# A change to a kernel

A Trainium2 kernel in Tile. Each change is traced through the code before it is run; then its result is given, and at the end why.

## The inputs

From the reference program:

~~~python
D_MODEL = 1024
BATCH = 1
SEQ = 2048
DEPTH = 1
MLA_HEADS = 8
Q_LORA_RANK = 384
KV_LORA_RANK = 128
QK_NOPE_DIM = 64
QK_ROPE_DIM = 32
V_HEAD_DIM = 64
QK_HEAD_DIM = QK_NOPE_DIM + QK_ROPE_DIM
MLA_WIDTH = MLA_HEADS * V_HEAD_DIM
Q_BLOCK = 128
ROPE_THETA = 10000.0
SGU_GROUPS = 8
SGU_GROUP_DIM = 64
SGU_WIDTH = SGU_GROUPS * SGU_GROUP_DIM
CHUNK = 128
RMS_EPS = 1e-6
LN_EPS = 1e-5
DN_ALPHA = (2.0 * DEPTH) ** 0.25
DN_BETA = (8.0 * DEPTH) ** -0.25
IN_SPLITS = (Q_LORA_RANK, KV_LORA_RANK, QK_ROPE_DIM, MLA_WIDTH,
             SGU_WIDTH, SGU_WIDTH, SGU_WIDTH, D_MODEL, D_MODEL)
IN_WIDTH = sum(IN_SPLITS)
kernel_name = "hybrid_mla_sgu_gated_deepnorm"
_first_inputs = setup_inputs
_narrow_inputs = setup_inputs
~~~

The reference program's inputs, by name, type and shape:

~~~text
x: float32 [1, 2048, 1024]
positions: int32 [1, 2048]
w_in: float32 [1, 1024, 4640]
b_in: float32 [1, 4640]
g_q: float32 [1, 384]
w_uq: float32 [1, 384, 8, 96]
g_kv: float32 [1, 128]
w_ukv: float32 [1, 128, 8, 128]
w_oa: float32 [1, 512, 1024]
sgu_ln_g: float32 [1, 512]
sgu_ln_b: float32 [1, 512]
w_s: float32 [1, 8, 128, 128]
b_s: float32 [1, 8, 128]
w_ob: float32 [1, 512, 1024]
w_out: float32 [1, 1024, 1024]
ln_g: float32 [1, 1024]
ln_b: float32 [1, 1024]
~~~

## The kernel

This version passes the check below. Lines that stand in the diff are not repeated here, as marked.

~~~python
from contextlib import ExitStack
import numpy as np
import concourse.bass as bass
import concourse.tile as tile
from concourse import mybir
from concourse._compat import with_exitstack
F32 = mybir.dt.float32
F32R = mybir.dt.float32r
BF16 = mybir.dt.bfloat16
I32 = mybir.dt.int32
AF = mybir.ActivationFunctionType
ALU = mybir.AluOpType
AX = mybir.AxisListType
PSUM = bass.MemoryType.PSUM
DRAM = bass.MemoryType.DRAM
P = 128
S = 2048
D = 1024
KD = D // P
H = 8
QR, KVR = 384, 128
DN, DR, DV = 64, 32, 64
DH = DN + DR
LAT = QR + KVR + DR
W = 512
C = 512
NT = S // P
SCALE = DH ** -0.5
RMS_EPS = 1e-6
LN_EPS = 1e-5
ALPHA = 2.0 ** 0.25
NEG = -1.0e30
INV_FREQ = [float.fromhex(v) for v in (
    '0x1.0000000000000p+0', '0x1.1feb340000000p-1', '0x1.43d1360000000p-2',
    '0x1.6c310e0000000p-3', '0x1.99999a0000000p-4', '0x1.ccab860000000p-5',
    '0x1.030dc40000000p-5', '0x1.235a720000000p-6', '0x1.47ae140000000p-7',
    '0x1.7089380000000p-8', '0x1.9e7c6e0000000p-9', '0x1.d22a500000000p-10',
# ... lines 38 to 43 stand in the diff
                        wsT, bsT, w_ab, w_out, ln_g, ln_b, out):
    nc = tc.nc
    act, dve, pool, pe, sp = nc.scalar, nc.vector, nc.gpsimd, nc.tensor, nc.sync
    def split(src, hi, lo):
# ... lines 48 to 59 stand in the diff
    krd = dram.tile([2, DR, S], F32, name="krd")
    vd = dram.tile([H, P, NT, 2 * DV], F32, name="vd")
    otd = dram.tile([W, S], F32, name="otd")
    mxd = dram.tile([W, S], F32, name="mxd")
    gd = dram.tile([MT, P, S], F32, name="gd")
    rd = dram.tile([H, S], F32, name="rd")
    cp = ctx.enter_context(tc.tile_pool(name="cp", bufs=1))
    ident = cp.tile([P, P], F32, name="ident")
    dve.memset(ident, 0.0)
    pool.affine_select(out=ident, in_=ident, compare_op=ALU.not_equal, fill=1.0,
# ... lines 70 to 87 stand in the diff
    xs = xs_cm.__enter__()
    xT_v = xT.rearrange("(k p) s -> p k s", p=P)
    xt = {}
    def load_x(c):
        hi = xp.tile([P, KD, C], F32R, tag="xh", name=f"xh{c}")
        lo = xp.tile([P, KD, C], F32R, tag="xl", name=f"xl{c}")
        for k in range(0, KD, 2):
            st = xs.tile([P, 2, C], F32, tag="st", name="xst")
            sp.dma_start(st, xT_v[:, k:k + 2, c * C:(c + 1) * C])
            for j in range(2):
                split(st[:, j, :], hi[:, k + j, :], lo[:, k + j, :])
        xt[c] = (hi, lo)
    with ExitStack() as ph:
        wp = ph.enter_context(tc.tile_pool(name="p1w", bufs=1))
        wk = ph.enter_context(tc.tile_pool(name="p1k", bufs=2))
        ev = ph.enter_context(tc.tile_pool(name="p1e", bufs=3))
        ps_l = ph.enter_context(tc.tile_pool(name="p1l", bufs=2, space=PSUM))
        ps_t = ph.enter_context(tc.tile_pool(name="p1t", bufs=2, space=PSUM))
        ps_u = ph.enter_context(tc.tile_pool(name="p1u", bufs=2, space=PSUM))
        wlh = wp.tile([P, KD, LAT], F32R, name="wlh")
        wll = wp.tile([P, KD, LAT], F32R, name="wll")
        hi0 = xp.tile([P, KD, C], F32R, tag="xh", name="xh0")
        lo0 = xp.tile([P, KD, C], F32R, tag="xl", name="xl0")
        for k in range(0, KD, 2):
# ... lines 112 to 118 stand in the diff
        xt[0] = (hi0, lo0)
        blat = wp.tile([P, LAT], F32, name="blat")
        sp.dma_start(blat, b_lat.partition_broadcast(P))
        cc = wp.tile([P, NT, 16], F32, name="cc")
        sn = wp.tile([P, NT, 16], F32, name="sn")
        ns = wp.tile([P, NT, 16], F32, name="ns")
        posi = wp.tile([P, NT], I32, name="posi")
        sp.dma_start(posi, pos)
        fr = wp.tile([P, 16], F32, name="fr")
# ... lines 128 to 142 stand in the diff
            dve.scalar_tensor_tensor(ra, rb, -cst, ra, op0=ALU.mult, op1=ALU.add)
        PI = 3.1415925
        dve.tensor_scalar(ra, ra, PI, -PI, op0=ALU.min, op1=ALU.max)
        act.activation(sn, ra, AF.Sin)
        dve.tensor_scalar(rb, ra, -1.0, None, op0=ALU.mult)
        dve.tensor_tensor(rb, rb, ra, op=ALU.min)
        dve.tensor_scalar(rb, rb, float(np.pi / 2), None, op0=ALU.add)
        act.activation(cc, rb, AF.Sin)
        dve.tensor_scalar(ns, sn, -1.0, None, op0=ALU.mult)
        wqh = wp.tile([P, 3, H * DH], F32R, name="wqh")
        wql = wp.tile([P, 3, H * DH], F32R, name="wql")
        wkh = wp.tile([P, 2 * W], F32R, name="wkh")
        wkl = wp.tile([P, 2 * W], F32R, name="wkl")
        gq = wp.tile([P, 3], F32, name="gq")
        gk = wp.tile([P, 1], F32, name="gk")
        sp.dma_start(gq, g_q)
        sp.dma_start(gk, g_kv)
        for t in range(3):
            st = xs.tile([P, 2, C], F32, tag="st", name="uqs")
            v = st.rearrange("p a b -> p (a b)")[:, :H * DH]
            sp.dma_start(v, w_uq[:, t, :])
            dve.tensor_scalar(v, v, gq[:, t:t + 1], SCALE, op0=ALU.mult, op1=ALU.mult)
            split(v, wqh[:, t, :], wql[:, t, :])
        st = xs.tile([P, 2, C], F32, tag="st", name="uks")
        v = st.rearrange("p a b -> p (a b)")
        sp.dma_start(v, w_ukv)
        dve.tensor_scalar(v, v, gk, None, op0=ALU.mult)
        split(v, wkh, wkl)
        def rope(dst, src, t0, n, heads, nm):
            def tb(tab):
                a = tab[:, t0:t0 + n, :]
                if heads > 1:
                    a = a.to_broadcast([P, heads, 16])
                return a
# ... lines 177 to 249 stand in the diff
                for f in range(3):
                    mm3(ps[:, :256], (lh[:, f, tk], ll[:, f, tk]),
# ... lines 252 to 287 stand in the diff
        wp = ph.enter_context(tc.tile_pool(name="p2w", bufs=1))
        wk = ph.enter_context(tc.tile_pool(name="p2k", bufs=2))
        ps_a = ph.enter_context(tc.tile_pool(name="p2a", bufs=3, space=PSUM))
        ps_m = ph.enter_context(tc.tile_pool(name="p2m", bufs=2, space=PSUM))
        ps_t = ph.enter_context(tc.tile_pool(name="p2t", bufs=1, space=PSUM))
        wvh = wp.tile([P, KD, W], F32R, name="wvh")
        wvl = wp.tile([P, KD, W], F32R, name="wvl")
        for k in range(0, KD, 2):
            st = xs.tile([P, 2, W], F32, tag="st", name="wvs")
            sp.dma_start(st, w_v[:, k:k + 2, :])
            split(st, wvh[:, k:k + 2, :], wvl[:, k:k + 2, :])
        def bcast(src, nm):
            t = wp.tile([P, W], F32, name=nm)
            sp.dma_start(t, src.partition_broadcast(P))
            return t
        bv, sgg, sgb = bcast(b_v, "bv"), bcast(sg_g, "sgg"), bcast(sg_b, "sgb")
        bs = wp.tile([P, H], F32, name="bs")
        sp.dma_start(bs, bsT)
        wsh = wp.tile([P, H, P], F32R, name="wsh")
        wsl = wp.tile([P, H, P], F32R, name="wsl")
        st = xs.tile([P, 2, C], F32, tag="st", name="wsst")
        v = st.rearrange("p a (b d) -> p (a b) d", d=P)
        sp.dma_start(v, wsT)
        pool.affine_select(out=v, in_=v, compare_op=ALU.is_ge, fill=0.0, base=0,
                           pattern=[[0, H], [1, P]], channel_multiplier=-1)
        split(v, wsh, wsl)
        for c in (2, 3, 0, 1):
            if c == 0:
                load_x(0)
                load_x(1)
            xh, xl = xt[c]
            vh = wk.tile([P, 4, W], F32R, tag="vh", bufs=1, name="vh")
            vl = wk.tile([P, 4, W], F32R, tag="vl", bufs=1, name="vl")
            for t in range(4):
                tk = slice(t * P, (t + 1) * P)
                ps = ps_a.tile([P, W], F32, tag="a", name="psa")
                for k in range(KD):
                    mm3(ps, (xh[:, k, tk], xl[:, k, tk]), (wvh[:, k, :], wvl[:, k, :]),
                        k == 0, k == KD - 1)
                gv = wk.tile([P, W], F32, tag="gv", bufs=3, name="gv")
                dve.tensor_tensor(gv, ps, bv, op=ALU.add)
                act.activation(gv, gv, AF.Gelu_apprx_tanh)
                bst = wk.tile([P, 6], F32, tag="bst", name="bst")
                mv = wk.tile([P, 2], F32, tag="mv", name="mv")
                rs = wk.tile([P, 1], F32, tag="rs", name="rs")
                tm = wk.tile([P, 1], F32, tag="tm", name="tm")
                dve.bn_stats(bst, gv)
                dve.bn_aggr(mv, bst)
                rsqrt(rs, mv[:, 1:2], 1.0, LN_EPS, tm, half[:, :1])
                dve.tensor_scalar(gv, gv, mv[:, 0:1], rs, op0=ALU.subtract, op1=ALU.mult)
                dve.tensor_tensor(gv, gv, sgg, op=ALU.mult)
                dve.tensor_tensor(gv, gv, sgb, op=ALU.add)
                split(gv, vh[:, t, :], vl[:, t, :])
            um = wk.tile([P, 4, W], F32, tag="um", bufs=1, name="um")
            for g2 in range(4):
                pm = ps_m.tile([P, 2, 4, 64], F32, tag="m", name="psm")
                for e in range(2):
                    g = 2 * g2 + e
                    ds = slice(g * 64, (g + 1) * 64)
                    mm3(pm[:, e], (wsh[:, g, :], wsl[:, g, :]),
                        (vh[:, :, ds], vl[:, :, ds]), True, True)
# ... lines 349 to 355 stand in the diff
                    pe.transpose(pt[:, t * P:(t + 1) * P], um[:, t, m * P:(m + 1) * P], ident)
                mo = wk.tile([P, C], F32, tag="mo", name="mo")
                act.copy(mo, pt)
                sp.dma_start(mxd[m * P:(m + 1) * P, c * C:(c + 1) * C], mo)
# ... lines 360 to 366 stand in the diff
        ps_g = ph.enter_context(tc.tile_pool(name="p3G", bufs=2, space=PSUM))
        def gates():
            for cs2 in ((0, 1), (2, 3)):
# ... lines 370 to 376 stand in the diff
                    wl = fw.tile([P, KD, P], F32R, tag="fwl", name="fwl")
# ... lines 378 to 390 stand in the diff
            Vt = kp.tile([P, NT, 2 * DV], F32R, tag="V", name="V")
            for i, K in enumerate((Kh, Kl)):
                sp.dma_start(K[:DN, :].bitcast(F32), kd[h, i])
# ... lines 394 to 410 stand in the diff
                sts = []
                for i, (k0, n) in enumerate(tiles):
# ... lines 413 to 429 stand in the diff
                for i, (k0, n) in enumerate(tiles):
# ... lines 431 to 503 stand in the diff
        wol = wp.tile([P, KD, D], F32R, name="wol")
        lng = wp.tile([P, D], F32, name="lng")
        lnb = wp.tile([P, D], F32, name="lnb")
        def load_wout(k):
            st = wk.tile([P, 2, 4, P], F32, tag="wst", name="wost")
            v = st.rearrange("p a b c -> p (a b c)")
            sp.dma_start(v, w_out[:, k, :])
            split(v, woh[:, k, :], wol[:, k, :])
        for c in range(4):
            tok = slice(c * C, (c + 1) * C)
            yah = yp.tile([P, 4, C], F32R, tag="yah", name="yah")
            yal = yp.tile([P, 4, C], F32R, tag="yal", name="yal")
            ybh = yp.tile([P, 4, C], F32R, tag="ybh", name="ybh")
            ybl = yp.tile([P, 4, C], F32R, tag="ybl", name="ybl")
# ... lines 518 to 531 stand in the diff
                fs = slice(f * P, (f + 1) * P)
                o = wk.tile([P, C], F32, tag="o", name="o")
                z = wk.tile([P, C], F32, tag="z", name="z")
# ... lines 535 to 541 stand in the diff
                dve.tensor_tensor(o, o, z, op=ALU.mult)
                split(o, yah[:, f, :], yal[:, f, :])
            mh = yp.tile([P, KD, C], F32R, tag="mh", name="mh")
            ml = yp.tile([P, KD, C], F32R, tag="ml", name="ml")
            for m in range(8):
                st = wk.tile([P, 2, 4, P], F32, tag="wst", name="wabst")
                sp.dma_start(st, w_ab[m])
                wh = wk.tile([P, 2, 4, P], F32R, tag="wh", name="wabh")
                wl = wk.tile([P, 2, 4, P], F32R, tag="wl", name="wabl")
                split(st, wh, wl)
                ga = wk.tile([P, C], F32, tag="ga", name="ga")
# ... lines 553 to 568 stand in the diff
                    load_wout(m)
            if c == 0:
                sp.dma_start(lng, ln_g.partition_broadcast(P))
                sp.dma_start(lnb, ln_b.partition_broadcast(P))
            for t in range(4):
                tk = slice(t * P, (t + 1) * P)
                row = slice(c * C + t * P, c * C + (t + 1) * P)
                xr = wk.tile([P, D], F32, tag="xr", name="xr")
                sp.dma_start(xr, x[row, :])
                bst = wk.tile([P, 2, 6], F32, tag="bst", name="bst")
                for n in range(2):
                    ns_ = slice(n * 512, (n + 1) * 512)
                    po = ps_o.tile([P, 512], F32, tag="o", name="po4")
# ... lines 582 to 598 stand in the diff
    x = np.asarray(i["x"])[0]
    w = np.asarray(i["w_in"])[0]
    b = np.asarray(i["b_in"])[0]
    wk = w.reshape(KD, P, -1)
    za, u, v, zb, ga, gb = 544, 1056, 1568, 2080, 2592, 3616
    feat = [o + P * m for o, n in ((za, 4), (u, 4), (zb, 4), (ga, 8), (gb, 8)) for m in range(n)]
    a = {
        "xT": x.T, "x": x,
        "pos": np.asarray(i["positions"])[0].reshape(NT, P).T,
        "invf": np.array(INV_FREQ, dtype=np.float32),
        "w_lat": wk[:, :, :LAT].transpose(1, 0, 2),
        "b_lat": b[:LAT],
        "w_v": wk[:, :, v:v + W].transpose(1, 0, 2),
        "b_v": b[v:v + W],
        "w_feat": np.stack([wk[:, :, o:o + P].transpose(1, 0, 2) for o in feat]),
        "b_feat": np.stack([b[o:o + P] for o in feat], axis=1),
        "g_q": np.asarray(i["g_q"])[0].reshape(3, P).T,
        "g_kv": np.asarray(i["g_kv"])[0].reshape(P, 1),
        "sg_g": np.asarray(i["sgu_ln_g"])[0], "sg_b": np.asarray(i["sgu_ln_b"])[0],
        "wsT": np.asarray(i["w_s"])[0].transpose(2, 0, 1),
        "bsT": np.asarray(i["b_s"])[0].T,
        "w_out": np.asarray(i["w_out"])[0].reshape(KD, P, D).transpose(1, 0, 2),
        "ln_g": np.asarray(i["ln_g"])[0], "ln_b": np.asarray(i["ln_b"])[0],
    }
    uq = np.asarray(i["w_uq"])[0].reshape(3, P, H, DH).transpose(1, 0, 2, 3)
    a["w_uq"] = np.concatenate([uq[..., :DN].reshape(P, 3, H * DN), uq[..., DN:].reshape(P, 3, H * DR)], axis=2)
    uk = np.asarray(i["w_ukv"])[0]
    a["w_ukv"] = np.concatenate([uk[..., :DN].reshape(P, W), uk[..., DN:].reshape(P, W)], axis=1)
    ab = np.stack([np.asarray(i["w_oa"])[0], np.asarray(i["w_ob"])[0]]).reshape(2, 4, P, 8, P)
    a["w_ab"] = ab.transpose(3, 2, 0, 1, 4)
    return {k: c(v) for k, v in a.items()}
_INS = ["xT", "x", "pos", "invf", "w_lat", "b_lat", "w_v", "b_v", "w_feat", "b_feat",
        "g_q", "w_uq", "g_kv", "w_ukv", "sg_g", "sg_b", "wsT", "bsT", "w_ab", "w_out", "ln_g", "ln_b"]
def kernel(**inputs):
    import concourse.bacc as _bacc
    from concourse.bass_utils import run_bass_kernel_spmd as _run
    laid = _layout(inputs)
    nc = _bacc.Bacc("TRN2", target_bir_lowering=False, num_devices=1)
    arrays, args = {}, []
    for name in _INS:
        a = laid[name]
        arrays[f"in_{name}_dram"] = a
        args.append(nc.dram_tensor(f"in_{name}_dram", a.shape, mybir.dt.from_np(a.dtype), kind="ExternalInput").ap())
    args.append(nc.dram_tensor("out_0_dram", (S, D), F32, kind="ExternalOutput").ap())
    with tile.TileContext(nc) as tc:
        hybrid_layer_kernel(tc, *args)
    r = _run(nc, [arrays], core_ids=[0])
    return r.results[0]["out_0_dram"].reshape(1, S, D)
~~~

## The check

Each version is built for the chip and then run in the instruction-level simulator with its race detector on. The run must end, and the outputs must be finite and agree with the reference within bounds. A version can fail by a data race, a semaphore race, a deadlock, NaN or inf, wrong values, a read of memory that it has not written, or a refusal by the build. The simulator fills memory that was never written with NaN and refuses most reads of bytes that still belong to an earlier tile. Tile gives a tile its slot at its first write; tiles of one tag take their slots in the order in which the code first writes them, while other ready work may be reordered; a deadlock over slots is found when the kernel is built.

## Change 1, to the kernel above

~~~diff
--- before.py
+++ after.py
@@ -38,6 +38,8 @@
     '0x1.0624de0000000p-10', '0x1.26d42c0000000p-11', '0x1.4b96be0000000p-12',
     '0x1.74eea60000000p-13')]
 MT_ZA, MT_U, MT_ZB, MT_GA, MT_GB, MT = 0, 4, 8, 12, 20, 28
+MT_ORDER = [m for f in range(4) for m in (MT_U + f, MT_ZB + f, MT_ZA + f)] + list(range(MT_GA, MT))
+FILL = 1.3
 @with_exitstack
 def hybrid_layer_kernel(ctx, tc, xT, x, pos, invf, w_lat, b_lat, w_v, b_v,
                         w_feat, b_feat, g_q, w_uq, g_kv, w_ukv, sg_g, sg_b,
@@ -48,12 +50,18 @@
         act.copy(hi, src)
         dve.tensor_tensor(lo, src, hi.bitcast(F32), op=ALU.subtract)
     def mm3(ps, a, b, first, last):
-        pe.matmul(ps, a[0], b[0], start=first, stop=False)
-        pe.matmul(ps, a[0], b[1], start=False, stop=False)
-        pe.matmul(ps, a[1], b[0], start=False, stop=last)
+        mm(ps, a[0], b[0], start=first, stop=False)
+        mm(ps, a[0], b[1], start=False, stop=False)
+        mm(ps, a[1], b[0], start=False, stop=last)
     def rsqrt(dst, ssum, scale, eps, tmp, half):
         dve.tensor_scalar(tmp, ssum, scale, eps, op0=ALU.mult, op1=ALU.add)
         pool.tensor_tensor(dst, tmp, half, op=ALU.pow)
+    keep = [False]
+    def inorder(ins):
+        if keep[0]:
+            tc.keep_in_program_order(ins)
+    def mm(*args, **kw):
+        inorder(pe.matmul(*args, **kw))
     dram = ctx.enter_context(tc.tile_pool(name="dram", bufs=1, space=DRAM))
     qd = dram.tile([H, 2, DH, S], F32, name="qd")
     kd = dram.tile([H, 2, DN, S], F32, name="kd")
@@ -70,18 +78,16 @@
                        base=0, pattern=[[-1, P]], channel_multiplier=1)
     ident_b = cp.tile([P, P], BF16, name="ident_b")
     dve.tensor_copy(ident_b, ident)
-    maskf = cp.tile([P, P], F32, name="maskf")
-    dve.memset(maskf, 0.0)
-    pool.affine_select(out=maskf, in_=maskf, compare_op=ALU.is_ge, fill=NEG,
+    mask_b = cp.tile([P, P], BF16, name="mask_b")
+    dve.memset(mask_b, 0.0)
+    pool.affine_select(out=mask_b, in_=mask_b, compare_op=ALU.is_ge, fill=NEG,
                        base=0, pattern=[[-1, P]], channel_multiplier=1)
-    mask_b = cp.tile([P, P], BF16, name="mask_b")
-    dve.tensor_copy(mask_b, maskf)
-    half = cp.tile([P, 16], F32, name="half")
+    half = cp.tile([P, 2], F32, name="half")
     dve.memset(half, -0.5)
     bft = cp.tile([P, MT], F32, name="bft")
     sp.dma_start(bft, b_feat)
-    ls = cp.tile([P, H, NT, 4], F32, name="ls")
-    dve.memset(ls, 0.0)
+    bfh = cp.tile([P, MT], F32, name="bfh")
+    dve.tensor_scalar(bfh, bft, 0.5, None, op0=ALU.mult)
     xp_cm = tc.tile_pool(name="xp", bufs=2, side="right")
     xp = xp_cm.__enter__()
     xs_cm = tc.tile_pool(name="xs", bufs=3, side="right")
@@ -112,7 +118,7 @@
             st = xs.tile([P, 2, C], F32, tag="st", name="xst")
             sp.dma_start(st, xT_v[:, k:k + 2, 0:C])
             for j in range(2):
-                ws = wk.tile([P, LAT], F32, tag="lat", bufs=3, name="wst")
+                ws = wk.tile([P, LAT], F32, tag="lat", name="wst")
                 act.dma_start(ws, w_lat[:, k + j, :])
                 split(st[:, j, :], hi0[:, k + j, :], lo0[:, k + j, :])
                 split(ws, wlh[:, k + j, :], wll[:, k + j, :])
@@ -128,15 +134,14 @@
         sp.dma_start(fr, invf.partition_broadcast(P))
         posf = wp.tile([P, NT], F32, name="posf")
         dve.tensor_copy(posf, posi)
-        ra = wp.tile([P, NT, 16], F32, name="ra")
-        rb = wp.tile([P, NT, 16], F32, name="rb")
+        ra = wk.tile([P, NT, 16], F32, tag="qr", name="ra")
+        rb = wk.tile([P, NT, 16], F32, tag="qr", name="rb")
         dve.tensor_tensor(ra, posf.unsqueeze(2).to_broadcast([P, NT, 16]),
                           fr.unsqueeze(1).to_broadcast([P, NT, 16]), op=ALU.mult)
         MAGIC = 12582912.0
         dve.tensor_scalar(rb, ra, float(1.0 / (2.0 * np.pi)), MAGIC, op0=ALU.mult, op1=ALU.add)
         dve.tensor_scalar(rb, rb, -MAGIC, None, op0=ALU.add)
         C1 = 6.28125
-        C2 = float(np.float32(2.0 * np.pi - C1).view(np.uint32) & np.uint32(0xFFFFF000))
         C2 = float(np.uint32(np.float32(2.0 * np.pi - C1).view(np.uint32) & np.uint32(0xFFFFE000)).view(np.float32))
         C3 = float(np.float32(2.0 * np.pi - C1 - C2))
         for cst in (C1, C2, C3):
@@ -177,73 +182,65 @@
             m = n * heads
             s4 = src.rearrange("p m (a b) -> p m a b", a=2)
             d4 = dst.rearrange("p m (a b) -> p m a b", a=2)
-            t = wk.tile([P, m, 2, 16], F32, tag=f"rt{m}", name=nm)
+            t = wk.tile([P, m, 2, 16], F32, tag=f"rt{m}", bufs=1, name=nm)
             for a in range(2):
                 dve.tensor_tensor(d4[:, :, a, :], s4[:, :, a, :], tb(cc), op=ALU.mult)
                 dve.tensor_tensor(t[:, :, a, :], s4[:, :, 1 - a, :], tb(ns if a == 0 else sn), op=ALU.mult)
             dve.tensor_tensor(d4, d4, t, op=ALU.add)
-        lat_n = {}
-        krb = {}
-        def latent(c, t):
+        krs = {}
+        def latent(c, ts):
             xh, xl = xt[c]
-            tk = slice(t * P, (t + 1) * P)
-            lat = wk.tile([P, LAT], F32, tag="lat", bufs=3, name="lat")
-            for h2 in range(2):
+            pss = {}
+            for t in ts:
+                for h2 in range(2):
+                    pss[t, h2] = ps_l.tile([P, 272], F32, tag=f"l{h2}", name="psl")
+            order = ([(k, t, h2) for k in range(KD) for t in ts for h2 in range(2)] if len(ts) > 1
+                     else [(k, t, h2) for t in ts for h2 in range(2) for k in range(KD)])
+            for k, t, h2 in order:
+                tk = slice(t * P, (t + 1) * P)
                 cs = slice(h2 * 272, (h2 + 1) * 272)
-                ps = ps_l.tile([P, 272], F32, tag=f"l{h2}", name="psl")
-                for k in range(KD):
-                    mm3(ps, (xh[:, k, tk], xl[:, k, tk]),
-                        (wlh[:, k, cs], wll[:, k, cs]), k == 0, k == KD - 1)
-                dve.tensor_tensor(lat[:, cs], ps, blat[:, cs], op=ALU.add)
-            sq = wk.tile([P, QR], F32, tag="sq", name="sq")
-            ss = wk.tile([P, 2], F32, tag="ss", name="ss")
-            act.activation(sq, lat[:, :QR], AF.Square, scale=float(QR ** -0.5), accum_out=ss[:, 0:1])
-            act.activation(sq[:, :KVR], lat[:, QR:QR + KVR], AF.Square, scale=float(KVR ** -0.5), accum_out=ss[:, 1:2])
-            rs = wk.tile([P, 2], F32, tag="rs", name="rs")
-            rsqrt(rs, ss, 1.0, RMS_EPS, ss, half[:, :2])
-            cn = wk.tile([P, QR + KVR], F32, tag="cn", name="cn")
-            dve.tensor_scalar(cn[:, :QR], lat[:, :QR], rs[:, 0:1], None, op0=ALU.mult)
-            dve.tensor_scalar(cn[:, QR:], lat[:, QR:QR + KVR], rs[:, 1:2], None, op0=ALU.mult)
-            kr = wk.tile([P, 1, DR], F32, tag="kr", bufs=6, name="kr")
-            rope(kr, lat[:, QR + KVR:].unsqueeze(1), 4 * c + t, 1, 1, "krt")
-            lat_n[c, t] = (cn, kr)
-        def latent_T(c, t, lh, ll, psk):
-            cn, kr = lat_n.pop((c, t))
+                mm3(pss[t, h2], (xh[:, k, tk], xl[:, k, tk]),
+                    (wlh[:, k, cs], wll[:, k, cs]), k == 0, k == KD - 1)
+            res = []
+            for t in ts:
+                lat = wk.tile([P, LAT], F32, tag="lat", name="lat")
+                for h2 in range(2):
+                    cs = slice(h2 * 272, (h2 + 1) * 272)
+                    dve.tensor_tensor(lat[:, cs], pss[t, h2], blat[:, cs], op=ALU.add)
+                cn = wk.tile([P, QR + KVR], F32, tag="cn", name="cn")
+                ss = wk.tile([P, 2], F32, tag="ss", name="ss")
+                act.activation(cn[:, :QR], lat[:, :QR], AF.Square, scale=float(QR ** -0.5), accum_out=ss[:, 0:1])
+                act.activation(cn[:, QR:], lat[:, QR:QR + KVR], AF.Square, scale=float(KVR ** -0.5),
+                               accum_out=ss[:, 1:2])
+                rs = wk.tile([P, 2], F32, tag="rs", name="rs")
+                rsqrt(rs, ss, 1.0, RMS_EPS, ss, half[:, :2])
+                dve.tensor_scalar(cn[:, :QR], lat[:, :QR], rs[:, 0:1], None, op0=ALU.mult)
+                dve.tensor_scalar(cn[:, QR:], lat[:, QR:QR + KVR], rs[:, 1:2], None, op0=ALU.mult)
+                kr = wk.tile([P, 1, DR], F32, tag="kr", bufs=6, name="kr")
+                rope(kr, lat[:, QR + KVR:].unsqueeze(1), 4 * c + t, 1, 1, "krt")
+                krs[c, t] = kr
+                res.append(cn)
+            return res
+        def latent_T(t, cn, lh, ll):
             pt = ps_t.tile([P, 4, P], F32, tag="pt", name="pt")
             for f in range(4):
                 pe.transpose(pt[:, f, :], cn[:, f * P:(f + 1) * P], ident)
             tk = slice(t * P, (t + 1) * P)
             split(pt, lh[:, :, tk], ll[:, :, tk])
+        def evict(ps, rows, dst):
+            e = ev.tile([P, 2, C], F32R, tag="e", name="e")
+            split(ps, e[:rows, 0, :], e[:rows, 1, :])
+            n = rows // dst.shape[1]
+            for j in range(n):
+                r = slice(j * dst.shape[1], (j + 1) * dst.shape[1])
+                sp.dma_start(dst[j], e[r].bitcast(F32))
         def up(c, lh, ll):
-            t0 = c * C
-            tok = slice(t0, t0 + C)
-            def evict(ps, rows, dests, n=C):
-                hi = ev.tile([P, C], F32R, tag="eh", name="eh")
-                lo = ev.tile([P, C], F32R, tag="el", name="el")
-                split(ps, hi[:rows, :n], lo[:rows, :n])
-                for r0, r1, dst in dests:
-                    sp.dma_start(dst[0], hi[r0:r1, :n].bitcast(F32))
-                    sp.dma_start(dst[1], lo[r0:r1, :n].bitcast(F32))
+            tok = slice(c * C, (c + 1) * C)
             pk = ps_t.tile([DR, C], F32, tag="pt", name="pk")
             for t in range(4):
-                pe.transpose(pk[:, t * P:(t + 1) * P], krb[c, t][:, 0, :], ident)
-            evict(pk, DR, [(0, DR, (krd[0, :, tok], krd[1, :, tok]))])
-            for j in range(4):
-                ps = ps_u.tile([P, C], F32, tag="u", name="psk")
-                cs = slice(j * P, (j + 1) * P)
-                mm3(ps, (wkh[:, cs], wkl[:, cs]), (lh[:, 3, :], ll[:, 3, :]), True, True)
-                evict(ps, P, [(e * DN, (e + 1) * DN, (kd[2 * j + e, 0, :, tok], kd[2 * j + e, 1, :, tok]))
-                              for e in range(2)])
-            for t in range(4):
-                tk = slice(t * P, (t + 1) * P)
-                ps = ps_u.tile([P, C], F32, tag="u", name="psv")
-                mm3(ps, (lh[:, 3, tk], ll[:, 3, tk]), (wkh[:, W:], wkl[:, W:]), True, True)
-                vt = ev.tile([P, H, 2, DV], F32R, tag="vt", bufs=2, name="vt")
-                p3 = ps.rearrange("p (h d) -> p h d", h=H)
-                split(p3, vt[:, :, 0, :], vt[:, :, 1, :])
-                sp.dma_start(vd[:, :, 4 * c + t, :].rearrange("h p d -> p h d"),
-                             vt.rearrange("p h a d -> p h (a d)").bitcast(F32))
-            prs = [ps_t.tile([P, C], F32, tag="pt", name="pr") for _ in range(2)]
+                pe.transpose(pk[:, t * P:(t + 1) * P], krs[c, t][:, 0, :], ident)
+            evict(pk, DR, krd.unsqueeze(0)[:, :, :, tok].rearrange("e i r s -> e r i s"))
+            qrs = ev.tile([P, 2, 2, C], F32R, tag="qrs", bufs=1, name="qrs")
             for t in range(4):
                 tk = slice(t * P, (t + 1) * P)
                 ps = ps_u.tile([P, C], F32, tag="u", name="psr")
@@ -252,36 +249,47 @@
                         (wqh[:, f, W:], wql[:, f, W:]), f == 0, f == 2)
                 qr = wk.tile([P, H, DR], F32, tag="qr", name="qr")
                 rope(qr, ps[:, :256].rearrange("p (h d) -> p h d", h=H), 4 * c + t, 1, H, "qrt")
+                ps = ps_u.tile([P, C], F32, tag="u", name="psk")
+                cs = slice(t * P, (t + 1) * P)
+                mm3(ps, (wkh[:, cs], wkl[:, cs]), (lh[:, 3, :], ll[:, 3, :]), True, True)
+                evict(ps, P, kd[2 * t:2 * t + 2, :, :, tok].rearrange("e i r s -> e r i s"))
+                ps = ps_u.tile([P, C], F32, tag="u", name="psv")
+                mm3(ps, (lh[:, 3, tk], ll[:, 3, tk]), (wkh[:, W:], wkl[:, W:]), True, True)
+                e = ev.tile([P, 2, C], F32R, tag="e", name="ve")
+                vt = e.rearrange("p a b -> p (a b)").rearrange("p (h i d) -> p h i d", h=H, i=2)
+                split(ps.rearrange("p (h d) -> p h d", h=H), vt[:, :, 0, :], vt[:, :, 1, :])
+                sp.dma_start(vd[:, :, 4 * c + t, :].rearrange("h p d -> p h d"),
+                             vt.rearrange("p h i d -> p h (i d)").bitcast(F32))
                 q2 = qr.rearrange("p h d -> p (h d)")
+                pr = ps_t.tile([P, 2, P], F32, tag="pt", name="pr")
                 for e in range(2):
-                    pe.transpose(prs[e][:, tk], q2[:, e * P:(e + 1) * P], ident)
-            for e in range(2):
-                evict(prs[e], P, [(j * DR, (j + 1) * DR,
-                                   (qd[4 * e + j, 0, DN:, tok], qd[4 * e + j, 1, DN:, tok]))
-                                  for j in range(4)])
-            for j in range(4):
+                    pe.transpose(pr[:, e, :], q2[:, e * P:(e + 1) * P], ident)
+                split(pr, qrs[:, :, 0, tk], qrs[:, :, 1, tk])
                 ps = ps_u.tile([P, C], F32, tag="u", name="psq")
-                cs = slice(j * P, (j + 1) * P)
                 for f in range(3):
                     mm3(ps, (wqh[:, f, cs], wql[:, f, cs]), (lh[:, f, :], ll[:, f, :]), f == 0, f == 2)
-                evict(ps, P, [(e * DN, (e + 1) * DN, (qd[2 * j + e, 0, :DN, tok], qd[2 * j + e, 1, :DN, tok]))
-                              for e in range(2)])
-        pend = None
+                evict(ps, P, qd[2 * t:2 * t + 2, :, :DN, tok].rearrange("e i r s -> e r i s"))
+                if t < 3:
+                    yield
+            for h in range(H):
+                r = slice(h % 4 * DR, (h % 4 + 1) * DR)
+                sp.dma_start(qd[h, :, DN:, tok].rearrange("i r s -> r i s"), qrs[r, h // 4].bitcast(F32))
+            yield
+        pend = iter(())
         for c in range(4):
             if c > 0:
                 load_x(c)
-            lh = wk.tile([P, 4, C], F32R, tag="lh", bufs=1, name="lh")
-            ll = wk.tile([P, 4, C], F32R, tag="ll", bufs=1, name="ll")
-            for t in range(4):
-                latent(c, t)
-                krb[c, t] = lat_n[c, t][1]
-                if t > 0:
-                    latent_T(c, t - 1, lh, ll, None)
-                if t == 0 and pend is not None:
-                    up(*pend)
-            latent_T(c, 3, lh, ll, None)
-            pend = (c, lh, ll)
-        up(*pend)
+            lh = wk.tile([P, 4, C], F32R, tag="lh", name="lh")
+            ll = wk.tile([P, 4, C], F32R, tag="ll", name="ll")
+            for ts in ([(0, 1), (2,), (3,)] if c == 0 else [(0,), (1,), (2,), (3,)]):
+                cns = latent(c, ts)
+                for t in ts:
+                    next(pend, None)
+                for t, cn in zip(ts, cns):
+                    latent_T(t, cn, lh, ll)
+            pend = up(c, lh, ll)
+        for _ in pend:
+            pass
     fw_cm = tc.tile_pool(name="fw", bufs=2, side="right")
     fw = fw_cm.__enter__()
     with ExitStack() as ph:
@@ -349,7 +357,8 @@
                 for e in range(2):
                     g = 2 * g2 + e
                     ds = slice(g * 64, (g + 1) * 64)
-                    dve.tensor_scalar(um[:, :, ds], pm[:, e], bs[:, g:g + 1], None, op0=ALU.add)
+                    dve.tensor_scalar(um[:, :, ds], pm[:, e], bs[:, g:g + 1], 0.25,
+                                      op0=ALU.add, op1=ALU.mult)
             for m in range(4):
                 pt = ps_t.tile([P, C], F32, tag="t", name="ptu")
                 for t in range(4):
@@ -360,7 +369,7 @@
     with ExitStack() as ph:
         kp = ph.enter_context(tc.tile_pool(name="p3k", bufs=2))
         pp = ph.enter_context(tc.tile_pool(name="p3p", bufs=4))
-        sm = ph.enter_context(tc.tile_pool(name="p3s", bufs=4))
+        sm = ph.enter_context(tc.tile_pool(name="p3s", bufs=2))
         ps_s = ph.enter_context(tc.tile_pool(name="p3S", bufs=4, space=PSUM))
         ps_t = ph.enter_context(tc.tile_pool(name="p3T", bufs=1, space=PSUM))
         ps_o = ph.enter_context(tc.tile_pool(name="p3O", bufs=1, space=PSUM))
@@ -370,7 +379,8 @@
                 if cs2[0]:
                     load_x(2)
                     load_x(3)
-                for m in range(MT):
+                gu = {}
+                for m in MT_ORDER:
                     st = xs.tile([P, KD, P], F32, tag="st", name="fst")
                     sp.dma_start(st, w_feat[m])
                     wh = fw.tile([P, KD, P], F32R, tag="fwh", name="fwh")
@@ -378,13 +388,36 @@
                     split(st, wh, wl)
                     for c in cs2:
                         xh, xl = xt[c]
+                        tok = slice(c * C, (c + 1) * C)
                         ps = ps_g.tile([P, C], F32, tag="g", name="psg")
                         for k in range(KD):
                             mm3(ps, (wh[:, k, :], wl[:, k, :]), (xh[:, k, :], xl[:, k, :]),
                                 k == 0, k == KD - 1)
+                            if k < KD - 1:
+                                yield
                         o = fw.tile([P, C], F32, tag="fo", name="fo")
+                        if m >= MT_GA:
+                            act.activation(o, ps, AF.Tanh, scale=0.5, bias=bfh[:, m:m + 1])
+                            sp.dma_start(gd[m, :, tok], o)
+                            yield
+                            continue
                         dve.tensor_scalar(o, ps, bft[:, m:m + 1], None, op0=ALU.add)
-                        sp.dma_start(gd[m, :, c * C:(c + 1) * C], o)
+                        t = fw.tile([P, C], F32, tag="ft", name="ft")
+                        if MT_U <= m < MT_ZB:
+                            act.activation(t, o, AF.Square)
+                            dve.tensor_scalar(t, t, 0.044715, 1.0, op0=ALU.mult, op1=ALU.add)
+                            dve.tensor_tensor(t, t, o, op=ALU.mult)
+                            act.activation(t, t, AF.Tanh, scale=float(np.sqrt(2.0 / np.pi)))
+                            g = fw.tile([P, C], F32, tag="gu", bufs=3, name="gu")
+                            dve.scalar_tensor_tensor(g, t, 1.0, o, op0=ALU.add, op1=ALU.mult)
+                            gu[m - MT_U, c] = g
+                        else:
+                            act.activation(t, o, AF.Tanh, scale=0.5)
+                            dve.scalar_tensor_tensor(o, t, 1.0, o, op0=ALU.add, op1=ALU.mult)
+                            if m >= MT_ZB:
+                                dve.tensor_tensor(o, o, gu.pop((m - MT_ZB, c)), op=ALU.mult)
+                            sp.dma_start(gd[m, :, tok], o)
+                        yield
         def head(h):
             Kh = kp.tile([DH, S], F32R, tag="Kh", name="Kh")
             Kl = kp.tile([DH, S], F32R, tag="Kl", name="Kl")
@@ -394,17 +427,16 @@
                 sp.dma_start(K[DN:, :].bitcast(F32), krd[i])
             sp.dma_start(Vt.bitcast(F32), vd[h])
             return Kh, Kl, Vt
+        probs = {}
         def scores(h, hd, qc):
             Kh, Kl, Vt = hd
-            Qh = kp.tile([DH, 256], F32R, tag="Qh", name="Qh")
-            Ql = kp.tile([DH, 256], F32R, tag="Ql", name="Ql")
-            for i, Q in enumerate((Qh, Ql)):
-                sp.dma_start(Q.bitcast(F32), qd[h, i, :, qc * 256:(qc + 1) * 256])
-            res = []
+            Qt = kp.tile([DH, 2, 256], F32R, tag="Q", name="Q")
+            sp.dma_start(Qt.bitcast(F32), qd[h, :, :, qc * 256:(qc + 1) * 256].rearrange("i r s -> r i s"))
+            res = probs[h, qc] = []
             for j in range(2):
                 b = 2 * qc + j
                 L = (b + 1) * P
-                qs = slice(j * P, (j + 1) * P)
+                Qh, Ql = (Qt[:, i, j * P:(j + 1) * P] for i in range(2))
                 tiles = [(k0, min(512, L - k0)) for k0 in range(0, L, 512)]
                 mx = sm.tile([P, 4], F32, tag="mx", name="mx")
                 nm = sm.tile([P, 1], F32, tag="nm", name="nm")
@@ -413,17 +445,18 @@
                     ps = ps_s.tile([P, 512], F32, tag="s", name="pss")
                     last = i == len(tiles) - 1
                     ks = slice(k0, k0 + n)
-                    pe.matmul(ps[:, :n], Qh[:, qs], Kh[:, ks], start=True, stop=False)
-                    pe.matmul(ps[:, :n], Qh[:, qs], Kl[:, ks], start=False, stop=False)
-                    pe.matmul(ps[:, :n], Ql[:, qs], Kh[:, ks], start=False, stop=not last)
+                    mm(ps[:, :n], Qh, Kh[:, ks], start=True, stop=False)
+                    mm(ps[:, :n], Qh, Kl[:, ks], start=False, stop=False)
+                    mm(ps[:, :n], Ql, Kh[:, ks], start=False, stop=not last)
                     if last:
-                        pe.matmul(ps[:, n - P:n], ident_b, mask_b, start=False, stop=True)
+                        mm(ps[:, n - P:n], ident_b, mask_b, start=False, stop=True)
                     if len(tiles) == 1:
                         dve.tensor_reduce(nm, ps[:, :n], axis=AX.X, op=ALU.max, negate=True)
                     else:
                         dve.tensor_reduce(mx[:, i:i + 1], ps[:, :n], axis=AX.X, op=ALU.max)
                     sts.append(ps)
-                    yield
+                    if not last:
+                        yield 3 * n / 2.4
                 if len(tiles) > 1:
                     dve.tensor_reduce(nm, mx[:, :len(tiles)], axis=AX.X, op=ALU.max, negate=True)
                 pr = pp.tile([P, S], F32, tag="p", name="pr")
@@ -431,73 +464,96 @@
                     act.activation(pr[:, k0:k0 + n], sts[i][:, :n], AF.Exp, bias=nm,
                                    accum_out=ls[:, h, b, i:i + 1])
                 res.append(pr)
-            probs[h, qc] = res
-        probs = {}
+                yield 3 * n / 2.4
         def weighted(h, hd, qc):
             Vt = hd[2]
             pr = probs.pop((h, qc))
             po = ps_o.tile([P, 256], F32, tag="o", name="po")
             nk = 2 * (qc + 1)
+            def pv(k, ph_, pl_):
+                for i in range(2):
+                    q0 = P if (k == nk - 2 and i == 1) else 0
+                    mm(po[:, q0:], Vt[:, k + i, :], ph_[:, i, q0:], start=k + i == 0, stop=False)
+                    mm(po[:, q0:], Vt[:, k + i, :], pl_[:, i, q0:], start=False, stop=k + i == nk - 1)
+            pend = None
             for k in range(0, nk, 2):
+                if pend:
+                    pv(*pend)
                 pt = ps_t.tile([P, 2, 256], F32, tag="t", name="pt")
-                ph_ = pp.tile([P, 2, 256], F32R, tag="ph", bufs=3, name="ph")
-                pl_ = pp.tile([P, 2, 256], F32R, tag="pl", bufs=3, name="pl")
+                ph_ = pp.tile([P, 2, 256], F32R, tag="ph", bufs=2, name="ph")
+                pl_ = pp.tile([P, 2, 256], F32R, tag="pl", bufs=2, name="pl")
                 last = k == nk - 2
                 for i in range(2):
                     for j in range(2):
                         if last and i == 1 and j == 0:
                             continue
-                        pe.transpose(pt[:, i, j * P:(j + 1) * P], pr[j][:, (k + i) * P:(k + i + 1) * P], ident)
+                        inorder(pe.transpose(pt[:, i, j * P:(j + 1) * P],
+                                             pr[j][:, (k + i) * P:(k + i + 1) * P], ident))
                 if last:
                     split(pt[:, 0, :], ph_[:, 0, :], pl_[:, 0, :])
                     split(pt[:, 1, P:], ph_[:, 1, P:], pl_[:, 1, P:])
                 else:
                     split(pt, ph_, pl_)
-                for i in range(2):
-                    q0 = P if (last and i == 1) else 0
-                    pe.matmul(po[:, q0:], Vt[:, k + i, :], ph_[:, i, q0:], start=k + i == 0, stop=False)
-                    pe.matmul(po[:, q0:], Vt[:, k + i, :], pl_[:, i, q0:], start=False, stop=k + i == nk - 1)
-                yield
+                pend = (k, ph_, pl_)
+                yield 8 * 109.0
+            pv(*pend)
             o1 = sm.tile([DV, 256], F32, tag="o1", name="o1")
             o2 = sm.tile([DV, 256], F32, tag="o2", name="o2")
             act.copy(o1, po[DV:, :])
             dve.tensor_tensor(o2, po[:DV, :], o1, op=ALU.add)
             sp.dma_start(otd[h * DV:(h + 1) * DV, qc * 256:(qc + 1) * 256], o2)
+            yield 1.0
         def attention():
+            order = [(h, qc if h % 2 == 0 else 7 - qc) for h in range(H) for qc in range(8)]
+            hds = {0: head(0)}
             prev = None
-            hds = {0: head(0)}
-            order = [(h, qc) for h in range(H) for qc in range(8)]
-            for h, qc in order:
-                if qc == 0 and h + 1 < H:
+            for n, (h, qc) in enumerate(order + [(None, None)]):
+                if h is not None and n % 8 == 1 and h + 1 < H:
                     hds[h + 1] = head(h + 1)
-                a = scores(h, hds[h], qc)
-                b = weighted(*prev) if prev else iter(())
-                while True:
-                    da = next(a, 1)
-                    db = next(b, 1)
-                    if da and db:
-                        break
-                    yield
-                prev = (h, hds[h], qc)
-            for _ in weighted(*prev):
-                yield
-        for _ in attention():
-            pass
+                a = scores(h, hds[h], qc) if h is not None else iter(())
+                b = weighted(prev[0], hds[prev[0]], prev[1]) if prev else iter(())
+                na = sum((2 * qc + j) // 4 + 1 for j in range(2)) if h is not None else 1
+                nb = prev[1] + 2 if prev else 1
+                ia = ib = 0
+                while ia < na or ib < nb:
+                    if ib >= nb or (ia < na and ia * nb <= ib * na):
+                        ia += 1
+                        cost = next(a, None)
+                    else:
+                        ib += 1
+                        cost = next(b, None)
+                    if cost is not None:
+                        yield cost
+                assert next(a, None) is None and next(b, None) is None
+                prev = (h, qc)
+        ls = sm.tile([P, H, NT, 4], F32, tag="ls", bufs=1, name="ls")
+        dve.memset(ls, 0.0)
+        fill = gates()
+        keep[0] = True
+        credit = 0.0
+        for cost in attention():
+            credit += cost * FILL
+            while credit > 0.0:
+                credit -= 650.0
+                next(fill, None)
         l1 = sm.tile([P, H * NT], F32, tag="l1", bufs=1, name="l1")
         dve.tensor_reduce(l1, ls.rearrange("p h b i -> p (h b) i"), axis=AX.X, op=ALU.add)
+        dve.tensor_scalar(l1, l1, 2.0, None, op0=ALU.mult)
         pl1 = ps_t.tile([P, P], F32, tag="t", name="pl1")
         pe.transpose(pl1, l1, ident)
         r1 = sm.tile([P, P], F32, tag="r1", bufs=1, name="r1")
         dve.reciprocal(r1, pl1)
         sp.dma_start(rd.rearrange("h (b q) -> (h b) q", q=P), r1)
-        gates()
+        left = sum(1 for _ in fill)
+        keep[0] = False
+        print("steps of gates left:", left)
     fw_cm.__exit__(None, None, None)
     xs_cm.__exit__(None, None, None)
     xp_cm.__exit__(None, None, None)
     with ExitStack() as ph:
+        yp = ph.enter_context(tc.tile_pool(name="p4y", bufs=1))
+        wk = ph.enter_context(tc.tile_pool(name="p4k", bufs=2))
         wp = ph.enter_context(tc.tile_pool(name="p4w", bufs=1))
-        wk = ph.enter_context(tc.tile_pool(name="p4k", bufs=2))
-        yp = ph.enter_context(tc.tile_pool(name="p4y", bufs=1))
         ps_a = ph.enter_context(tc.tile_pool(name="p4a", bufs=2, space=PSUM))
         ps_o = ph.enter_context(tc.tile_pool(name="p4o", bufs=3, space=PSUM))
         woh = wp.tile([P, KD, D], F32R, name="woh")
@@ -518,14 +574,9 @@
             for f in range(4):
                 fs = slice(f * P, (f + 1) * P)
                 y = wk.tile([P, C], F32, tag="y", name="y")
-                u = wk.tile([P, C], F32, tag="o", name="u")
                 z = wk.tile([P, C], F32, tag="z", name="zb")
                 sp.dma_start(y, mxd[fs, tok])
-                sp.dma_start(u, gd[MT_U + f, :, tok])
                 sp.dma_start(z, gd[MT_ZB + f, :, tok])
-                act.activation(u, u, AF.Gelu_apprx_tanh)
-                act.activation(z, z, AF.Silu)
-                dve.tensor_tensor(y, y, u, op=ALU.mult)
                 dve.tensor_tensor(y, y, z, op=ALU.mult)
                 split(y, ybh[:, f, :], ybl[:, f, :])
             for f in range(4):
@@ -535,7 +586,6 @@
                 r = wk.tile([P, C], F32, tag="r", name="r")
                 sp.dma_start(o, otd[fs, tok])
                 sp.dma_start(z, gd[MT_ZA + f, :, tok])
-                act.activation(z, z, AF.Silu)
                 for e in range(2):
                     sp.dma_start(r[e * DV:(e + 1) * DV, :], rd[2 * f + e, tok].partition_broadcast(DV))
                 dve.tensor_tensor(o, o, r, op=ALU.mult)
@@ -553,16 +603,14 @@
                 gb = wk.tile([P, C], F32, tag="gb", name="gb")
                 sp.dma_start(ga, gd[MT_GA + m, :, tok])
                 sp.dma_start(gb, gd[MT_GB + m, :, tok])
-                act.activation(ga, ga, AF.Sigmoid)
-                act.activation(gb, gb, AF.Sigmoid)
                 pb = ps_a.tile([P, C], F32, tag="b", name="pb")
                 pa = ps_a.tile([P, C], F32, tag="a", name="pa")
                 for f in range(4):
                     mm3(pb, (wh[:, 1, f, :], wl[:, 1, f, :]), (ybh[:, f, :], ybl[:, f, :]), f == 0, f == 3)
                 for f in range(4):
                     mm3(pa, (wh[:, 0, f, :], wl[:, 0, f, :]), (yah[:, f, :], yal[:, f, :]), f == 0, f == 3)
-                dve.tensor_tensor(gb, gb, pb, op=ALU.mult)
-                dve.tensor_tensor(ga, ga, pa, op=ALU.mult)
+                dve.scalar_tensor_tensor(gb, gb, 1.0, pb, op0=ALU.add, op1=ALU.mult)
+                dve.scalar_tensor_tensor(ga, ga, 1.0, pa, op0=ALU.add, op1=ALU.mult)
                 dve.tensor_tensor(ga, ga, gb, op=ALU.add)
                 split(ga, mh[:, m, :], ml[:, m, :])
                 if c == 0:
@@ -582,17 +630,15 @@
                     for k in range(KD):
                         mm3(po, (mh[:, k, tk], ml[:, k, tk]), (woh[:, k, ns_], wol[:, k, ns_]),
                             k == 0, k == KD - 1)
-                    dve.scalar_tensor_tensor(xr[:, ns_], xr[:, ns_], ALPHA, po, op0=ALU.mult, op1=ALU.add)
+                    dve.scalar_tensor_tensor(xr[:, ns_], xr[:, ns_], 2.0 * ALPHA, po, op0=ALU.mult, op1=ALU.add)
                     dve.bn_stats(bst[:, n, :], xr[:, ns_])
                 mv = wk.tile([P, 2], F32, tag="mv", name="mv")
                 rs = wk.tile([P, 1], F32, tag="rs", name="rs")
-                nb = wk.tile([P, 1], F32, tag="nb", name="nb")
                 tm = wk.tile([P, 1], F32, tag="tm", name="tm")
                 dve.bn_aggr(mv, bst)
-                rsqrt(rs, mv[:, 1:2], 1.0, LN_EPS, tm, half[:, :1])
-                dve.tensor_scalar(xr, xr, mv[:, 0:1], rs, op0=ALU.subtract, op1=ALU.mult)
-                dve.tensor_tensor(xr, xr, lng, op=ALU.mult)
-                dve.tensor_tensor(xr, xr, lnb, op=ALU.add)
+                rsqrt(rs, mv[:, 1:2], 1.0, 4.0 * LN_EPS, tm, half[:, :1])
+                dve.scalar_tensor_tensor(xr, xr, mv[:, 0:1], lng, op0=ALU.subtract, op1=ALU.mult)
+                dve.scalar_tensor_tensor(xr, xr, rs, lnb, op0=ALU.mult, op1=ALU.add)
                 sp.dma_start(out[row, :], xr)
 def _layout(i):
     c = np.ascontiguousarray
~~~

### Trace

1. The diff, hunk by hunk.
 - `MT_ORDER` and `FILL` are new. `mm3` goes through `mm`, which calls `tc.keep_in_program_order` while `keep[0]` is set.
 - Constants: `mask_b` is built in bf16 directly; `half` shrinks to [P,2]; `ls` leaves `cp`; `bfh` (half of `bft`) is added.
 - Phase 1: tag `lat` falls to 2 slots; `ra`/`rb` take tag `qr`; `rt*` has one slot; `lh`/`ll` have two; `latent` takes a list of token tiles; `up` becomes a generator; evictions use `e` [P,2,C] and `qrs`.
 - Phase 2: `um` is scaled by 0.25.
 - Phase 3: `gates` becomes a generator with tags `ft` and `gu`; `Qt` merges two tiles; `weighted` defers its PV matmuls; `attention` interleaves; `l1` is doubled.
 - Phase 4: pools reordered, activations dropped, factors of 2, fused normalisation.

2. Does phase 1 still fit? Bytes per partition, in 32-byte units.
 - `cp`: 512+256+256+32+128+128 = 1312. `xp`: 2·2·16384 = 65536. `xs`: 3·4096 = 12288.
 - `p1w`: 34816+2176+3072+192+18432+8192+64 = 66944.
 - `p1k`: lat 4352, cn 4096, ss/rs 128, kr 768, rt 1152, qr 2048, lh/ll 32768 = 45312. `p1e`: 12288+8192 = 20480.
 - Sum 211872. The Trainium skill's SBUF page gives 224 minus 16 KiB, about 208 KiB, which is 212992. It fits by about 1,000 bytes.

3. Phase 3 space.
 - `fw`: 16384+4096+4096+6144 = 30720. `p3k`: 32768+16384+4096 = 53248. `p3p`: 32768+8192 = 40960. `p3s`: 64+64+2048+2048+2048+512+512 = 7296.
 - With `cp`, `xp` and `xs` (79136) the total is 211360, below 212992. The old version came to 209856 by the same sum. Phase 2 with the larger `fw` stays near 192 KB. PSUM: phase 1 has l0 2, l1 2, pt 2, u 2 = 8 banks; phase 3 has 4+1+1+2 = 8.

4. `latent(0, (0,1))` opens four accumulations at once. `pss[t, h2]` takes both slots of `l0` and of `l1`, so each group has its own bank, and `k == 0` starts each one there. A `first_mm` clears only its own 2 KiB bank, so no group loses its bits. Two `cn` tiles live until `latent_T`; the tag has two slots. `cn[:, :QR]` serves as the Square output and is then overwritten by `dve.tensor_scalar`, a tracked write after write.

5. Do the generator steps of `up` line up? It yields after t = 0, 1, 2 and after the `qrs` stores: four. Each chunk calls `next(pend, None)` four times, chunk 1 after `latent(1,(0,))` first. At that moment five `kr` tiles exist out of six, so `krs[0, 0..3]` are intact. `lh` of chunk 2 needs the slot of chunk 0, whose last reader was emitted during chunk 1. Chunk 3 is drained by `for _ in pend`.

6. Shapes in `evict`. For `pk`, `dst` is [1,32,2,512], n = 32//32 = 1, source `e[0:32]` is [32,2,512]. For `psk`, `dst` is [2,64,2,512], n = 2, and columns `t*P` hold heads 2t and 2t+1, which is the slice of `kd`. `vt` views 1024 elements as 8·2·64. `qrs[r, h // 4]` is [32,2,512], with head 4e+j at rows 32j, as `pr[:, e, :]` was transposed. All agree with what `head` and `scores` read.

7. Attention step counts. For block b there are b//4+1 tiles, and `scores` yields once per tile (the last yield follows the Exps). With qc = 0: na = 2; qc = 7: b = 14, 15 give 4+4 = 8. `weighted` yields nk/2 + 1 = qc+2 = nb. After the loop both generators sit at their last yield, so the assertion gets None. The first trip has an empty `b`, the last an empty `a`; their single `next` returns None and is skipped.

8. Is `probs` or a K/V slot reused too early? `pr` has four slots: two of the current trip and two read by `weighted` of the previous one. `head(h + 1)` is emitted at n = 8h+1; the last use of head h−1 was `weighted` at n = 8h. Two slots suffice. `hds[prev[0]]` stays in the dict.

9. Deferred PV. At k the code runs `pv(*pend)` for k−2 before new `ph_`/`pl_` are written, and two slots cover that. The single `pt` is rewritten after both splits of k−2 have read it. With nk = 2, the first matmul has `start=True` over all 256 columns and k+i = 1 writes only `P:`. The unwritten part `ph_[:, 1, :P]` is never read, since q0 = P there too.

10. Could the kept PE order lock against slots? Each fixed edge follows emission order. `psg` has two slots and its eviction depends only on earlier work; `load_x(2)` and `load_x(3)` need slots of chunks 0 and 1, whose matmuls precede them. `gu` holds two tiles (c of one pair) until `gu.pop` at `MT_ZB + f`, with three slots. Emission order satisfies all the waits. The internals of `keep_in_program_order` are not visible, and the Trainium skill does not say.

11. `ls` is assigned before `attention()` is stepped, and `dve.memset(ls, 0.0)` fills the columns with no tile. Every generator closure sees the name by then.

12. Arithmetic. `(tanh(z/2)+1)·z` is 2·silu; `gu` is 2·gelu (tanh form); their product is 4 times and `um` carries 0.25. ZA doubled meets `l1` doubled. GA/GB use `scale=0.5` with `bfh`, so `ga+1` is 2·sigmoid. The mix is doubled, the residual uses `2.0 * ALPHA`, and variance times four meets `4.0 * LN_EPS`. The product with `lng` before `rs` is only a reordering. `gd` rows of `MT_U` are neither written nor read now.

13. Operand rules: `mask_b` on GpSimd is SBUF; −1e30 lies in bf16 range. `scalar_tensor_tensor(gb, gb, 1.0, pb)` has one PSUM tensor. All uses of `half` take at most two columns. Nothing illegal appears.

14. Weighing. No fault was followed to an end. The riskiest access is the SBUF total of phase 1, closed by 211872 against 212992; next is the reuse of `lh`/`kr` by the delayed `up`, closed by the four `next(pend, None)` per chunk. The remaining doubt is the unseen ordering call. The forecast is that the version passes.

Verdict before the run: it passes the check (chance of passing: 82 in 100).

### Result

The version passed the check.

## Why change 1 passed

A near version deadlocked:

~~~text
DeadlockException: Deadlock detected!
Tile pr_633 (needed by I-669, InstMatmult from kernel.py::262) is waiting for a slot of tag 'pr' (without tag= or offset=, a tile's tag is its name) of pool 'p1t' (bufs=1); all of that tag's slots are held by pr_632.
Tile psk_907 (needed by I-908, InstMatmult from kernel.py::64) is waiting for a slot of tag 'u' of pool 'p1u' (bufs=1); all of that tag's slots are held by psr_890.
Tile qr_900 (needed by I-902, InstTensorTensor from kernel.py::187) is waiting for a slot of tag 'qr' (without tag= or offset=, a tile's tag is its name) of pool 'p1k' (bufs=2); all of that tag's slots are held by qr_644, qr_772.
[cut]
~~~

From that version to this one (the hunks that bear on the fault; 2 others are left out):

~~~diff
--- before.py
+++ after.py
@@ -107,8 +107,8 @@
         wp = ph.enter_context(tc.tile_pool(name="p1w", bufs=1))
         wk = ph.enter_context(tc.tile_pool(name="p1k", bufs=2))
-        ev = ph.enter_context(tc.tile_pool(name="p1e", bufs=4))
+        ev = ph.enter_context(tc.tile_pool(name="p1e", bufs=3))
         ps_l = ph.enter_context(tc.tile_pool(name="p1l", bufs=2, space=PSUM))
-        ps_t = ph.enter_context(tc.tile_pool(name="p1t", bufs=1, space=PSUM))
-        ps_u = ph.enter_context(tc.tile_pool(name="p1u", bufs=1, space=PSUM))
+        ps_t = ph.enter_context(tc.tile_pool(name="p1t", bufs=2, space=PSUM))
+        ps_u = ph.enter_context(tc.tile_pool(name="p1u", bufs=2, space=PSUM))
         wlh = wp.tile([P, KD, LAT], F32R, name="wlh")
         wll = wp.tile([P, KD, LAT], F32R, name="wll")
@@ -238,5 +237,9 @@
         def up(c, lh, ll):
             tok = slice(c * C, (c + 1) * C)
-            prs = [ps_t.tile([P, C], F32, tag="pr", name="pr") for _ in range(2)]
+            pk = ps_t.tile([DR, C], F32, tag="pt", name="pk")
+            for t in range(4):
+                pe.transpose(pk[:, t * P:(t + 1) * P], krs[c, t][:, 0, :], ident)
+            evict(pk, DR, krd.unsqueeze(0)[:, :, :, tok].rearrange("e i r s -> e r i s"))
+            qrs = ev.tile([P, 2, 2, C], F32R, tag="qrs", bufs=1, name="qrs")
             for t in range(4):
                 tk = slice(t * P, (t + 1) * P)
@@ -259,6 +262,8 @@
                              vt.rearrange("p h i d -> p h (i d)").bitcast(F32))
                 q2 = qr.rearrange("p h d -> p (h d)")
+                pr = ps_t.tile([P, 2, P], F32, tag="pt", name="pr")
                 for e in range(2):
-                    pe.transpose(prs[e][:, tk], q2[:, e * P:(e + 1) * P], ident)
+                    pe.transpose(pr[:, e, :], q2[:, e * P:(e + 1) * P], ident)
+                split(pr, qrs[:, :, 0, tk], qrs[:, :, 1, tk])
                 ps = ps_u.tile([P, C], F32, tag="u", name="psq")
                 for f in range(3):
@@ -267,10 +272,7 @@
                 if t < 3:
                     yield
-            for e in range(2):
-                evict(prs[e], P, qd[4 * e:4 * e + 4, :, DN:, tok].rearrange("e i r s -> e r i s"))
-            pk = ps_t.tile([DR, C], F32, tag="pt", name="pk")
-            for t in range(4):
-                pe.transpose(pk[:, t * P:(t + 1) * P], krs[c, t][:, 0, :], ident)
-            evict(pk, DR, krd.unsqueeze(0)[:, :, :, tok].rearrange("e i r s -> e r i s"))
+            for h in range(H):
+                r = slice(h % 4 * DR, (h % 4 + 1) * DR)
+                sp.dma_start(qd[h, :, DN:, tok].rearrange("i r s -> r i s"), qrs[r, h // 4].bitcast(F32))
             yield
         pend = iter(())
~~~

The version holds because every rotary query transpose tile `pr` of `up` is released inside its own loop trip. `pr = ps_t.tile([P, 2, P], F32, tag="pt", name="pr")` takes one slot of tag `pt` (two slots), and `split(pr, qrs[:, :, 0, tk], qrs[:, :, 1, tk])` empties it at once. SBUF tile `qrs` carries the halves to the end of the loop.

The near version needed two `prs` tiles open over all four trips, under tag `pr` of a pool with `bufs=1`. The message says `pr_633` waits for the slot held by `pr_632`. `prs[0]` is freed only by its `evict` after the loop, which needs the transposes of every trip. Trip 2 needs `qr_900`, but both `qr` slots are held by `qr_644` and `qr_772`, whose second halves must be transposed into `pr_633`. That closes the cycle; the stalled `psk_907` behind `psr_890` follows from it.

The deciding rule comes from the message and the code: tiles alive together under one tag may not outnumber its slots. The earlier passing kernel also built two `prs`, but under `pt` with two slots. Keeping `tag="pr"` with `bufs=2` in this version would need ten PSUM banks of eight; not run.

The trace in hindsight. The forecast was right. The sums recount: 211872 and 211360 bytes against 212992, and eight banks in both phases. Step 5 comes nearest to the deciding point, with the four `next(pend, None)` calls and the `kr` and `lh` slots, but it never follows `pr`, `qr` and `qrs`. Step 10 tests slot waits only in phase 3, so the phase 1 cycle that the near run met was left unexamined, and step 14 ranks the SBUF total first without naming that cycle. Step 10 also left `keep_in_program_order` open; the pass settles that it causes no build deadlock here, and nothing about the chip.

To carry over. When a loop body becomes a generator or its PSUM tiles are rearranged, count for each tag the tiles that stay alive until after the loop against that tag's `bufs`, and follow which input tiles their later writes keep held.
